# A change to a kernel

A Trainium2 kernel in Tile. Each change is traced through the code before it is run; then its result is given, and at the end why.

## The inputs

From the reference program:

~~~python
D_MODEL = 2048
BATCH = 1
SEQ = 512
DEPTH = 2
DEC_BATCH = 1
DEC_SEQ = 64
PAST_LEN = 128
CHUNK = 64
N_MIXERS = 2
N_A_LAYERS = (DEPTH + 1) // 2
N_B_LAYERS = DEPTH // 2
EPS = 1e-6
NEG_INF = -1e30
A_HEADS = 16
A_HEAD_DIM = D_MODEL // A_HEADS
A_WIDTH = A_HEADS * A_HEAD_DIM
A_LEFT_CHUNKS = 8
A_WINDOW = A_LEFT_CHUNKS * CHUNK
A_BAND = A_WINDOW + CHUNK
REL_CLIP = 128
A_SCALE = A_HEAD_DIM ** -0.5
B_HEADS = 16
B_NOPE = 128
B_ROPE = 64
B_V = 128
B_QK = B_NOPE + B_ROPE
B_Q_RANK = D_MODEL // 4
B_KV_RANK = 512
B_WIDTH = B_HEADS * B_V
B_IN = B_Q_RANK + B_KV_RANK + B_ROPE + B_WIDTH
B_SCALE = B_QK ** -0.5
ROPE_THETA = 10000.0
Q_BLOCK = 128
kernel_name = 'hybrid_chunkband_mla_streaming_step'
_drawn_inputs = setup_inputs
def setup_inputs(seed: int = 0) -> dict:
    key = jax.random.key(seed)
    ks = jax.random.split(key, 26)
    f32 = jnp.float32
    def nrm(k, shape, scale):
        return jax.random.normal(k, shape, f32) * scale
    def gain(k, shape):
        return 1.0 + 0.01 * jax.random.normal(k, shape, f32)
    a_cache = min(A_WINDOW, PAST_LEN)
    na, nb = N_A_LAYERS, N_B_LAYERS
    return {
        'x_prompt': nrm(ks[0], (BATCH, SEQ, D_MODEL), 1.0),
        'x_sample': nrm(ks[1], (DEC_BATCH, DEC_SEQ, D_MODEL), 1.0),
        'cache_a_k': nrm(ks[2], (na, DEC_BATCH, a_cache, A_HEADS, A_HEAD_DIM), 1.0),
        'cache_a_v': nrm(ks[3], (na, DEC_BATCH, a_cache, A_HEADS, A_HEAD_DIM), 1.0),
        'cache_b_ckv': nrm(ks[4], (nb, DEC_BATCH, PAST_LEN, B_KV_RANK), 1.0),
        'cache_b_krope': nrm(ks[5], (nb, DEC_BATCH, PAST_LEN, B_ROPE), 1.0),
        'a_ln': gain(ks[6], (na, D_MODEL)),
        'w_a_in': nrm(ks[7], (na, D_MODEL, 4 * A_WIDTH), D_MODEL ** -0.5),
        'a_q_norm': gain(ks[8], (na, A_HEAD_DIM)),
        'a_k_norm': gain(ks[9], (na, A_HEAD_DIM)),
        'a_rel_bias': nrm(ks[10], (na, A_HEADS, 2 * REL_CLIP + 1), 0.2),
        'w_a_out': nrm(ks[11], (na, A_WIDTH, D_MODEL), A_WIDTH ** -0.5),
        'b_ln': gain(ks[12], (nb, D_MODEL)),
        'w_b_in': nrm(ks[13], (nb, D_MODEL, B_IN), D_MODEL ** -0.5),
        'b_q_a_norm': gain(ks[14], (nb, B_Q_RANK)),
        'w_b_uq': nrm(ks[15], (nb, B_Q_RANK, B_HEADS * B_QK), B_Q_RANK ** -0.5),
        'b_kv_a_norm': gain(ks[16], (nb, B_KV_RANK)),
        'w_b_uk': nrm(ks[17], (nb, B_KV_RANK, B_HEADS * B_NOPE), B_KV_RANK ** -0.5),
        'w_b_uv': nrm(ks[18], (nb, B_KV_RANK, B_HEADS * B_V), B_KV_RANK ** -0.5),
        'b_q_nope_norm': gain(ks[19], (nb, B_NOPE)),
        'b_k_nope_norm': gain(ks[20], (nb, B_NOPE)),
        'b_q_rope_norm': gain(ks[21], (nb, B_ROPE)),
        'b_k_rope_norm': gain(ks[22], (nb, B_ROPE)),
        'w_b_out': nrm(ks[23], (nb, B_WIDTH, D_MODEL), B_WIDTH ** -0.5),
    }
def setup_inputs(seed=0):
    import zlib
    import numpy as np
    out = dict(_drawn_inputs(seed))
    spreads = {}
    factors = {'a_ln': 5.536,
     'a_q_norm': 8.0,
     'a_k_norm': 5.043,
     'a_rel_bias': 4.244,
     'b_ln': 5.72,
     'b_q_a_norm': 8.0,
     'b_kv_a_norm': 5.603,
     'b_q_nope_norm': 8.0,
     'b_k_nope_norm': 8.0,
     'b_q_rope_norm': 8.0,
     'b_k_rope_norm': 6.953,
     'cache_a_k': 8.0,
     'cache_a_v': 8.0}
    for name, (base, spread) in spreads.items():
        noise = np.random.default_rng([zlib.crc32(name.encode()), seed]).standard_normal(out[name].shape)
        drawn = base * np.exp(spread * noise) if base else spread * noise
        out[name] = __import__('jax').numpy.asarray(drawn.astype(out[name].dtype))
    for name, factor in factors.items():
        out[name] = (out[name] * factor).astype(out[name].dtype)
    return out
~~~

## The kernel

This version passes the check below. Parts that the changes do not touch are left out, as marked.

~~~python
import numpy as np
import concourse.bass as bass
import concourse.tile as tile
from concourse import mybir
F32 = mybir.dt.float32
F32R = mybir.dt.float32r
AF = mybir.ActivationFunctionType
ALU = mybir.AluOpType
P = 128
D = 2048
KT = 16
NS = 64
NP = 512
N = NS + NP
NC = 128
NK = NC + N
PK = NC + NS
H = 16
EPS = 1e-6
BIG = 1e30
HUGE = 3e38
A_SCALE = 128 ** -0.5
B_SCALE = 192 ** -0.5
WH = 512
G_LNA, G_LNB, G_CQ, G_CKV, G_AQ, G_AK, G_QN, G_KN, G_QR, G_KR = 0, 16, 32, 36, 40, 41, 42, 43, 44, 45
N_G = 46
class Order:
    def __init__(self, slots):
        self.now = 0.0
        self.free = {t: [0.0] * n for t, n in slots.items()}
        self.streams = []
        self.count = 0
    def spawn(self, rank, gen):
        self.streams.append([rank, self.count, gen, 0.0])
        self.count += 1
        self.streams.sort(key=lambda s: s[:2])
    def ready_at(self, w):
        if w is None:
            return 0.0
        if isinstance(w, str):
            return min(self.free[w])
        if callable(w):
            return 0.0 if w() else None
        return w
    def run(self):
        while self.streams:
            at = [(self.ready_at(s[3]), s) for s in self.streams]
            at = [(t, s) for t, s in at if t is not None]
            assert at, "streams wait for each other"
            go = next((s for t, s in at if t <= self.now), None)
            if go is None:
                self.now = min(t for t, _ in at)
                continue
            try:
                go[3] = next(go[2])
            except StopIteration:
                self.streams.remove(go)
    def take(self, tag):
        f = self.free[tag]
        f[f.index(min(f))] = float("inf")
    def give(self, tag, after):
        f = self.free[tag]
        f[f.index(float("inf"))] = self.now + after
class Weights:
    def __init__(self, load, parts, ahead):
        self.load, self.parts, self.ahead = load, list(parts), ahead
        self.next, self.got = 0, []
    def prefetch(self, n):
        while len(self.got) < n and self.next < len(self.parts):
            self.got.append(self.load(*self.parts[self.next]))
            self.next += 1
    def get(self, ahead=None):
        self.prefetch((self.ahead if ahead is None else ahead) + 1)
        return self.got.pop(0)
def build(tc, xT, wa_in, wa_out, wb_in, wuq, wuk, wuqr, wuv, wb_out, kcT, vc, ckvcT, krcT, gains, rtab,
          ident, cosT, sinT, yT, kT, vT, ckvT, krT):
    nc = tc.nc
    nc.scalar.preload_act_table_set("natural_log_exp_and_others")
    with tc.manual_schedule(engines={mybir.EngineType.PE}):
        encoder(tc, xT, wa_in, wa_out, wb_in, wuq, wuk, wuqr, wuv, wb_out, kcT, vc, ckvcT, krcT, gains, rtab,
                ident, cosT, sinT, yT, kT, vT, ckvT, krT)
def encoder(tc, xT, wa_in, wa_out, wb_in, wuq, wuk, wuqr, wuv, wb_out, kcT, vc, ckvcT, krcT, gains, rtab,
            ident, cosT, sinT, yT, kT, vT, ckvT, krT):
    nc = tc.nc
    ACT = nc.scalar
    V = nc.vector
    od_ = Order({"mm": 2, "st": 1, "x": 2})
    def pool(name, bufs=1, side="left", space=None):
        kw = dict(name=name, bufs=bufs)
        if space is None:
            kw["side"] = side
            kw["reuse_waits"] = "tile"
        else:
            kw["space"] = space
        g = tc.tile_pool(**kw)
        return g, g.__enter__()
    def close(g):
        g.__exit__(None, None, None)
    g_d, dram = pool("dram", space=bass.MemoryType.DRAM)
    g_p, psum = pool("psum", space=bass.MemoryType.PSUM)
    g_c, cp = pool("const")
    g_w, wp = pool("weights")
    x1d = dram.tile([D, N], F32, name="x1d")
    od = dram.tile([D, N], F32, name="od")
    qrd = dram.tile([D, N], F32, name="qrd")
    qd = dram.tile([D, N], F32, name="qd")
    def ps_of(tag, name):
        od_.take(tag)
        if tag == "x":
            return psum.tile([P, 512], F32, tag="x", bufs=2, name=name)
        return psum.tile([P, 2, 512], F32, tag=tag, bufs=2 if tag == "mm" else 1, name=name)
    def two(ap):
        return ap.rearrange("p (c n) -> p c n", c=2)
    def matmul(out, lhs, rhs, start, stop, **kw):
        n = rhs.shape[-1]
        if rhs.dtype == F32R:
            od_.now += (n / 2.4 + 3) / 1e3 if n >= 256 else 0.213
        else:
            od_.now += 4 * (n / 2.4 + 2) / 1e3
        nc.tensor.matmul(out, lhs, rhs, start=start, stop=stop, **kw)
    def transpose(out, in_):
        od_.now += 0.109 * in_.shape[-1] / P
        nc.tensor.transpose(out=out, in_=in_, identity=idt)
    idt = cp.tile([P, P], F32, name="idt")
    gn = cp.tile([P, N_G], F32, name="gn")
    nc.gpsimd.dma_start(gn, gains)
    nc.gpsimd.dma_start(idt, ident)
    ones = cp.tile([P, P], F32R, name="ones")
    V.memset(ones.bitcast(F32), 1.0)
    blk = cp.tile([P, P], F32R, name="blk")
    V.memset(blk.bitcast(F32), 0.0)
    V.memset(blk[0:64, 0:64].bitcast(F32), 1.0)
    V.memset(blk[64:128, 64:128].bitcast(F32), 1.0)
    gs = cp.tile([P, 8], F32, name="gs")
    epst = cp.tile([P, 1], F32, name="epst")
    V.memset(epst, EPS)
    onet = cp.tile([P, 1], F32, name="onet")
    V.memset(onet, 1.0)
    def gain(col, to, factor):
        V.tensor_scalar_mul(gs[:, to:to + 1], gn[:, col:col + 1], factor)
        return gs[:, to:to + 1]
    gaq = gain(G_AQ, 0, A_SCALE / 256)
    gak = gain(G_AK, 1, -1.0 / 256)
    gqn = gain(G_QN, 2, B_SCALE / 256)
    gkn = gain(G_KN, 3, -1.0 / 256)
    gqr = gain(G_QR, 4, B_SCALE / 128)
    gkr = gain(G_KR, 5, -1.0 / 128)
    gkva = cp.tile([P, 4], F32, name="gkva")
    V.tensor_scalar_mul(gkva, gn[:, G_CKV:G_CKV + 4], -1.0 / 1024)
    gcq = cp.tile([P, 4], F32, name="gcq")
    V.tensor_scalar_mul(gcq, gn[:, G_CQ:G_CQ + 4], -1.0 / 1024)
    def split(src, hi, lo):
        ACT.copy(hi, src)
        V.tensor_tensor(out=lo, in0=src, in1=hi.bitcast(F32), op=ALU.subtract)
    def split_g(src, col, hi, lo):
        ACT.activation(hi, src, AF.Identity, scale=col)
        V.scalar_tensor_tensor(out=lo, in0=src, scalar=col, in1=hi.bitcast(F32),
                               op0=ALU.mult, op1=ALU.subtract)
    def wload(src, name):
        raw = wp.tile([P, WH], F32, tag="wraw", bufs=WRAW, name=name + "r")
        hi = wp.tile([P, WH], F32R, tag="whi", bufs=WHL, name=name + "h")
        lo = wp.tile([P, WH], F32R, tag="wlo", bufs=WHL, name=name + "l")
        nc.sync.dma_start(raw if len(src.shape) == 2 else raw.rearrange("p (w n) -> p w n", w=src.shape[1]), src)
        split(raw, hi, lo)
        return hi, lo
    def parts_of(w2d, tiles, name, n=4):
        for m in tiles:
            for part in range(n):
                yield w2d[m * P:(m + 1) * P, part * WH:(part + 1) * WH], f"{name}{m}_{part}"
    def mm3(out, lhs, rhs, first, last):
        for j, (a, b) in enumerate(((0, 0), (0, 1), (1, 0))):
            for c in range(len(out)):
                matmul(out[c], lhs[a], rhs[c][b], start=first and j == 0, stop=last and j == 2)
    def proj(ps, ws, xs, width, nkt=KT):
        hh = width // 2
        for kt in range(nkt):
            if kt % 4 == 0:
                hi, lo = ws.get()
            s = slice(kt % 4 * P, kt % 4 * P + P)
            mm3([ps[:, c, :hh] for c in range(2)], (hi[:, s], lo[:, s]),
                [[x[:, c * hh:(c + 1) * hh] for x in xs[kt]] for c in range(2)], kt == 0, kt == nkt - 1)
            yield None
    def two_first(parts):
        parts = list(parts)
        return [parts[j // 2 + j % 2 * 4] for j in range(8)] + parts[8:]
    def both(pss, name, ws, xs, before):
        for m in range(2):
            yield "mm"
            pss.append(ps_of("mm", f"{name}{m}"))
        gens = [proj(ps, ws, xs, N) for ps in pss]
        for kt in range(KT):
            yield from before(kt)
            for g in gens[:1] if kt >= KT - 2 else gens:
                next(g)
                yield None
        yield from gens[1]
    def beside(gen, other, n):
        for j, w in enumerate(gen):
            yield w
            if j % n == 0:
                next(other, None)
    def block_operands(o, o2, pool, name):
        L, R = slice(0, 288), slice(288, 576)
        X = {1: [], 2: [], 3: [], 4: [], 5: [], 6: [], 7: []}
        for j in range(8):
            X[1].append([x[:, L] for x in o2[j]])
            X[2].append([x[:, L] for x in o2[j + 8]])
            X[3].append([x[:, R] for x in o2[j + 8]])
        def put(p, j, src):
            if p == 4:
                hi, lo = [x[:, R] for x in o2[j]]
            else:
                hi = pool.tile([P, 288], F32R, tag="T", bufs=48, name=f"{name}T{p}h{j}")
                lo = pool.tile([P, 288], F32R, tag="T", bufs=48, name=f"{name}T{p}l{j}")
            split(src, hi, lo)
            X[p].append((hi, lo))
        def less(out, a, b):
            V.tensor_tensor(out=out, in0=a, in1=b, op=ALU.subtract)
        def neither(out, a, b):
            V.scalar_tensor_tensor(out=out, in0=a, scalar=-1.0, in1=b, op0=ALU.mult, op1=ALU.subtract)
        def form():
            for j in range(8):
                a, b = o(j)
                less(a[:, L], a[:, L], a[:, R])
                put(5, j, a[:, L])
                less(a[:, R], b[:, R], a[:, R])
                put(7, j, a[:, R])
                neither(b[:, R], b[:, R], a[:, L])
                put(6, j, b[:, R])
                neither(b[:, L], b[:, L], b[:, R])
                late.append(b[:, L])
                yield None
        def last():
            for j in range(8):
                put(4, j, late[j])
        late = []
        return X, form(), last
    SEQ = 5, 1, 2, 6, 4, 7, 3
    def block_weights(w2d, pairs, raw_tile, sum_tile, name):
        def loads():
            for m1, m2 in pairs:
                S = {}
                def block(i, k, c):
                    m, part = (m1, m2)[i - 1], 2 * k - 2 + c
                    return w2d[m * P:(m + 1) * P, part * WH:(part + 1) * WH]
                def add(t, src):
                    nc.gpsimd.dma_start(t, src, accum_op=ALU.add)
                for p in SEQ:
                    for c in range(2):
                        n_ = f"{name}{m1}p{p}{c}"
                        if p == 5:
                            t = S[c] = sum_tile(n_)
                        elif p in (6, 3):
                            t = S[c]
                        else:
                            t = raw_tile(n_)
                        if p in (1, 7):
                            nc.sync.dma_start(t, block(1, 1, c))
                        elif p == 2:
                            nc.sync.dma_start(t, block(1, 2, c))
                        elif p == 4:
                            nc.sync.dma_start(t, block(2, 2, c))
                        elif p == 5:
                            nc.sync.dma_start(t, block(2, 1, c))
                        if p == 5:
                            add(t, block(2, 2, c))
                        elif p == 6:
                            add(t, block(1, 1, c))
                        elif p == 3:
                            add(t, block(1, 2, c))
                        elif p == 7:
                            add(t, block(2, 1, c))
                        yield t, n_
        raws = Ahead(loads(), LOADS)
        for _ in range(14 * len(pairs)):
            src, n_ = raws.get()
            hi = wp.tile([P, WH], F32R, tag="whi", bufs=WHL, name=n_ + "h")
            lo = wp.tile([P, WH], F32R, tag="wlo", bufs=WHL, name=n_ + "l")
            split(src, hi, lo)
            yield hi, lo
    class Ahead:
        def __init__(self, gen, n):
            self.gen, self.n, self.got = gen, n, []
        def fill(self, n):
            while len(self.got) < n:
                x = next(self.gen, None)
                if x is None:
                    break
                self.got.append(x)
        def get(self):
            self.fill(self.n + 1)
            return self.got.pop(0)
    def block_pairs(w2d, X, pairs, raw_tile, sum_tile, residual, out_tile, done, name):
        L, R = slice(0, 288), slice(288, 576)
        ws = Ahead(block_weights(w2d, pairs, raw_tile, sum_tile, name), WHL - 2)
        for m1, m2 in pairs:
            n_ = f"{name}{m1}"
            x1, x2 = residual(m1), residual(m2)
            y1, y2 = out_tile(m1), out_tile(m2)
            for p in SEQ:
                if p == 1:
                    yield "mm"
                    a = ps_of("mm", n_ + "a")[:, 0, :288]
                elif p in (5, 2, 4):
                    yield "x"
                    b = ps_of("x", f"{n_}p{p}")[:, :288]
                if p == 5:
                    c5 = b
                ps = a if p in (1, 6, 7) else c5 if p in (5, 3) else b
                for c in range(2):
                    hi, lo = ws.get()
                    for j in range(4):
                        s = slice(j * P, (j + 1) * P)
                        xh, xl = X[p][4 * c + j]
                        ends = c == 1 and j == 3
                        begins = p not in (6, 7, 3) and c == 0 and j == 0
                        matmul(ps, hi[:, s], xh, begins, False, skip_group_check=True)
                        matmul(ps, hi[:, s], xl, False, False, skip_group_check=True)
                        matmul(ps, lo[:, s], xh, False, ends, skip_group_check=True)
                        yield None
                with tc.high_priority():
                    if p == 7:
                        V.tensor_tensor(out=two(y2), in0=two(y2), in1=ps[:, None, :].to_broadcast((P, 2, 288)),
                                        op=ALU.subtract)
                    else:
                        y, h_, add, op = {5: (y2, R, x2, ALU.subtract), 1: (y1, L, x1, ALU.add),
                                          2: (y1, L, y1, ALU.add), 6: (y1, R, x1, ALU.add),
                                          4: (y2, L, x2, ALU.subtract), 3: (y1, R, y1, ALU.add)}[p]
                        V.tensor_tensor(out=y[:, h_], in0=add[:, h_], in1=ps, op=op)
# ... lines 330 to 335 left out
    def square_sum(acc, src, tp, w, first, name):
        if first:
            ACT.activation(acc, src, AF.Square)
            return
        sq = tp("s1", F32, name + "sq")[:, :w]
        ACT.activation(sq, src, AF.Square)
        V.tensor_tensor(out=acc, in0=acc, in1=sq, op=ALU.add)
    def col_sums(sq, tp, w, ones_ap, name, wait=2.0):
        s2 = tp("s2", F32R, name + "s2")[:, :w]
        s3 = tp("s3", F32R, name + "s3")[:, :w]
        split(sq, s2, s3)
        h = w // 2
        yield od_.now + wait
        yield "st"
        st = ps_of("st", name + "st")
        for j, s in enumerate((s2, s3)):
            for c in range(2):
                matmul(st[:, c, :h], ones_ap, s[:, c * h:(c + 1) * h], start=j == 0, stop=j == 1)
        return st, sq, s2
# ... lines 355 to 370 left out
    def squares(src, tp, w, ones_ap, name):
        sq = tp("s1", F32, name + "sq")[:, :w]
        ACT.activation(sq, src, AF.Square)
        return (yield from col_sums(sq, tp, w, ones_ap, name, L_SQ))
    def rnorm(sums, n, w, base=None, coef=None, keep=None):
# ... lines 376 to 379 left out
        if plain:
            ACT.activation(two(t), ms, AF.Ln, scale=1.0 / n, bias=epst[:, 0:1])
        else:
            if base is None:
                V.tensor_scalar_add(two(keep), ms, n * EPS)
                ms = two(keep)
            else:
                V.scalar_tensor_tensor(out=ms, in0=two(base), scalar=coef, in1=ms, op0=ALU.mult, op1=ALU.add)
            ACT.activation(two(t), ms, AF.Ln, scale=1.0 / n)
        ACT.activation(y, t, AF.Exp, scale=-0.5)
        y = y.bitcast(F32)
        ACT.activation(t, y, AF.Square)
        V.scalar_tensor_tensor(out=two(t), in0=ms, scalar=n * EPS if plain else 0.0, in1=two(t),
                               op0=ALU.add, op1=ALU.mult)
        od_.give("st", L_ST)
        V.scalar_tensor_tensor(out=t, in0=t, scalar=3.0 * n, in1=y, op0=ALU.subtract, op1=ALU.mult)
        return t
    def scaled(raw, col, z):
        V.scalar_tensor_tensor(out=raw, in0=raw, scalar=col, in1=z, op0=ALU.mult, op1=ALU.mult)
    def raw_of(ps, tp, w, name):
        raw = tp("raw", F32, name)[:, :w]
        ACT.copy(two(raw), ps[:, :, :w // 2])
        od_.give("mm", L_M)
        return raw
    def gate(ps, rs, dst, tp, name):
        V.tensor_tensor(out=two(dst), in0=ps, in1=two(rs), op=ALU.mult)
        u = tp("s1", F32, name + "u")[:, :N]
        ACT.activation(u, dst, AF.Abs)
        ACT.activation(u, u, AF.Exp, scale=-1.0)
        ACT.activation(u, u, AF.Ln, bias=onet[:, 0:1])
        V.scalar_tensor_tensor(out=u, in0=dst, scalar=0.0, in1=u, op0=ALU.min, op1=ALU.subtract)
        ACT.activation(u, u, AF.Exp)
        V.tensor_tensor(out=dst, in0=dst, in1=u, op=ALU.mult)
    def softmax(s_ps, w, nb, pp, name):
        pr = pp.tile([P, 512], F32, tag="P", bufs=2, name=name + "P")[:, :w]
        sm = pp.tile([P, 4], F32, tag="sm", bufs=4, name=name + "sm")
        V.tensor_tensor_reduce(out=pr, in0=s_ps, in1=nb, op0=ALU.add, op1=ALU.min, scale=1.0,
                               scalar=HUGE, accum_out=sm[:, 0:1])
        od_.give("x", L_X)
        ACT.activation(pr, pr, AF.Exp, bias=sm[:, 0:1], scale=-1.0, accum_out=sm[:, 1:2])
        V.reciprocal(sm[:, 2:3], sm[:, 1:2])
        V.tensor_scalar_mul(pr, pr, sm[:, 2:3])
        return pr
    def attention(score, scored, tailing, nb, nbs, pt, late, pp, name):
        pr, done = {}, {}
        def s_tile(i):
            yield "x"
            s = ps_of("x", f"{name}s{i}")
            if i < 0:
                score(s[:, :256], 0, 0, 256)
                with tc.high_priority():
                    pr[i] = softmax(s[:, :PK], PK, nbs, pp, name + "s")
            else:
                w = (i + 1) * P
                score(s[:, :max(w, 256)], NS + i * P, PK, max(w, 256))
# ... lines 435 to 437 left out
        def t_tile(i):
# ... lines 439 to 441 left out
            if i < 0:
                transpose(tps[:, :P], pr[i][:, :P])
                transpose(tps[:NS, P:2 * P], pr[i][:, P:PK])
                pts = pp.tile([P, 2 * NS], F32, tag="pts", bufs=1, name=name + "pts")
# ... lines 446 to 448 left out
                pr[i] = pts
            else:
                for kt in range(i + 1):
                    transpose(tps[:, kt * P:(kt + 1) * P], pr[i][:, kt * P:(kt + 1) * P])
# ... lines 453 to 458 left out
        def o_tile(i):
# ... lines 460 to 465 left out
            if i < 0:
                matmul(o[:, :NS], vcache, pr[i][:, :NS], start=True, stop=False)
                matmul(o[:, :NS], vnew, pr[i][:NS, NS:], start=False, stop=True)
                c, n = 0, NS
            else:
                for kt in range(4):
                    q0 = min(kt, 2)
# ... lines 473 to 489 left out
    def make_pt(pp):
        pt = []
        for x in "hl":
            t = pp.tile([P, 13, P], F32R, name="pt" + x)
            V.memset(t[:, 11, :].bitcast(F32), 0.0)
            pt.append(t)
        return pt
    g_t1, t1 = pool("t1")
    g_o, op_ = pool("oa")
    g_at, ap_ = pool("atta", side="right")
    def tpa(tag, dt, name):
        return ap_.tile([P, N], dt, tag=tag, bufs={"acc": 1, "s1": S1A, "s2": S2A, "s3": S3A, "raw": 3}.get(tag, 2), name=name)
# ... lines 502 to 506 left out
    def load_x(kt):
        x = op_.tile([P, N], F32, tag="o", bufs=16, name=f"x{kt}")
        xs.append(x)
        nc.sync.dma_start(x, xT[kt * P:(kt + 1) * P, :])
        hi = t1.tile([P, N], F32R, tag="hl", bufs=32, name=f"hh{kt}")
        lo = t1.tile([P, N], F32R, tag="hl", bufs=32, name=f"hl{kt}")
        split_g(x, gn[:, G_LNA + kt:G_LNA + kt + 1], hi, lo)
        h.append((hi, lo))
# ... lines 515 to 517 left out
    EX = ap_.tile([P, N], F32, name="EX")
    rs = ap_.tile([P, N], F32, name="rs")
    ptA = make_pt(ap_)
    nbA = []
    for i in range(2):
        t = ap_.tile([P, 512], F32, name=f"nbA{i}")
# ... lines 524 to 527 left out
    def stats_a(acc):
        st = yield from col_sums(acc, tpa, N, ones, "lna", L_LN)
        z = rnorm(st, D, N, keep=EX)
        V.tensor_scalar_mul(rs, z, -0.5 / D)
        state["ln"] = od_.now + L_RS
    def head_a(hd):
        n_ = f"a{hd}"
        got = {}
        def qk_chain(which, ps):
            col = gak if which else gaq
            raw = raw_of(ps, tpa, N, f"{n_}raw{which}")
            if which:
                kc = ap_.tile([P, NC], F32, tag="kc", bufs=2, name=n_ + "kc")
                nc.sync.dma_start(kc, kcT[hd * P:(hd + 1) * P, :])
            yield lambda: state["ln"]
            st = yield from halves(raw, tpa, N, f"{n_}{which}")
# ... lines 544 to 547 left out
            if which == 0:
                hi = ap_.tile([P, N], F32R, tag="qh", bufs=1, name=n_ + "qh")
                lo = ap_.tile([P, N], F32R, tag="ql", bufs=1, name=n_ + "ql")
                split(raw, hi, lo)
            else:
                nc.gpsimd.dma_start(kT[hd * P:(hd + 1) * P, :], raw)
                hi = ap_.tile([P, NK], F32R, tag="kh", bufs=1, name=n_ + "kh")
                lo = ap_.tile([P, NK], F32R, tag="kl", bufs=1, name=n_ + "kl")
# ... lines 556 to 559 left out
        def v_chain(pss, tag):
            yield lambda: state["ln"]
            vt = tpa("raw", F32, n_ + "vt")
            for j, ps in enumerate(pss):
# ... lines 564 to 566 left out
                od_.give(tag, L_M)
            nc.gpsimd.dma_start(vT[hd * P:(hd + 1) * P, :], vt)
            vs = ap_.tile([P, 2, P], F32, tag="vs", bufs=2, name=n_ + "vs")
            nc.sync.dma_start(vs[:, 0, :], vc[hd * P:(hd + 1) * P, :])
            yield max(od_.now, state["ln"]) + 2.0
            yield "x"
# ... lines 573 to 580 left out
            vh = ap_.tile([P, 512], F32R, tag="vh", bufs=1, name=n_ + "vh")
            vl = ap_.tile([P, 512], F32R, tag="vl", bufs=1, name=n_ + "vl")
# ... lines 583 to 585 left out
        def g_chain(ps):
            sg = op_.tile([P, N], F32, tag="o", bufs=16, name=n_ + "sg")
            if hd == 0:
                ACT.copy(two(sg), ps)
                od_.give("st", L_M)
                ps = two(sg)
            yield lambda: state["ln"]
            gate(ps, rs, sg, tpa, n_)
            if hd > 0:
                od_.give("mm", L_M)
            got["g"] = sg, max(od_.now, state["ln"]) + L_G
        def bias():
            T = ap_.tile([P, 256], F32, tag="T", bufs=2, name=n_ + "T")
            nc.sync.dma_start(T, rtab[hd * P:(hd + 1) * P, :])
            nb = nbA[hd % 2]
            nbs = ap_.tile([P, PK], F32, tag="nbs", bufs=1, name=n_ + "nbs")
            V.tensor_scalar(out=nb[:, 256:], in0=T, scalar1=T[:, 0:1], scalar2=-1.0,
                            op0=ALU.subtract, op1=ALU.mult)
            V.tensor_copy(nbs, nb[:, 256:256 + PK])
            V.memset(nb[0:64, 448:], BIG)
            return nb, nbs
# ... lines 607 to 610 left out
            def score(out, q0, k0, n):
                mm3([out], (qh[:, q0:q0 + P], ql[:, q0:q0 + P]), [(kh[:, k0:k0 + n], kl[:, k0:k0 + n])],
                    True, True)
            def scored():
                state["scored"] = hd
            def late():
                if "v" not in got or "g" not in got:
                    return None
                vh, vl, vs = got["v"]
                return ([lambda kt, t=t: t[:, kt * P:(kt + 1) * P] for t in (vh, vl)],
                        vs[:, 0, :], vs[:NS, 1, :], got["g"])
            yield from attention(score, scored, lambda: None, nb, nbs, ptA, late, ap_, n_)
            oA[hd] = got["g"][0]
        od_.spawn(0, attend())
        if hd == 0:
            pq, pk, pg = (ps_of(tag, f"{n_}p{x}") for tag, x in (("mm", "q"), ("mm", "k"), ("st", "g")))
            pv = [ps_of("x", f"{n_}pv{c}") for c in range(2)]
            outs = [[p[:, c, :288] for c in range(2)] for p in (pq, pk)] + [[p[:, :288] for p in pv]]
            outs.append([pg[:, c, :288] for c in range(2)])
            acc = tpa("acc", F32, "lna_acc")
            for kt in range(KT):
                hi, lo = ws.get(3)
                for w in range(4):
                    s = slice(w * P, (w + 1) * P)
                    mm3(outs[w], (hi[:, s], lo[:, s]), [[x[:, c * 288:(c + 1) * 288] for x in h[kt]] for c in range(2)],
                        kt == 0, kt == KT - 1)
                yield None
                if kt + 4 < KT:
                    load_x(kt + 4)
                square_sum(acc, xs[kt], tpa, N, kt == 0, f"lna{kt}")
            od_.spawn(1, qk_chain(0, pq))
            od_.spawn(1, qk_chain(1, pk))
            od_.spawn(1, v_chain([p[:, None, :288] for p in pv], "x"))
            od_.spawn(1, g_chain(pg[:, :, :288]))
            od_.spawn(1, stats_a(acc))
            return
        for which in range(4):
            yield "mm"
            ps = ps_of("mm", f"{n_}p{which}")
            yield from proj(ps, ws, h, N)
            if which < 2:
                od_.spawn(1, qk_chain(which, ps))
            elif which == 2:
                od_.spawn(1, v_chain([ps[:, :, :288]], "mm"))
            else:
                od_.spawn(1, g_chain(ps[:, :, :288]))
    oA = [None] * H
    def layer_a():
        for hd in range(H):
            yield from head_a(hd)
        state["in"] = True
    def heads_a(kt):
        for j in range(kt, min(kt + 3, H)):
            if o2[j] is None:
                if j > kt and oA[j] is None:
                    break
                yield lambda: oA[j] is not None
                hi = t1.tile([P, N], F32R, tag="hl", bufs=32, name=f"oh{j}")
                lo = t1.tile([P, N], F32R, tag="hl", bufs=32, name=f"ol{j}")
                split(oA[j], hi, lo)
                o2[j] = hi, lo
    wo = Weights(wload, two_first(parts_of(wa_out, range(4), "wao")), 3)
    first = []
    def out_first_a():
        yield lambda: state["in"]
        yield from both(first, "ao", wo, o2, heads_a)
    od_.spawn(5, layer_a())
    od_.spawn(6, out_first_a())
    od_.run()
    close(g_at)
    g_T, Tp = pool("blocksa", side="right")
    X, form_a, last_a = block_operands(lambda j: (oA[j], oA[j + 8]), o2, Tp, "ao")
    g_ao, aop = pool("aout", side="right")
    def tpo(tag, dt, name):
        return aop.tile([P, N], dt, tag=tag, bufs=1 if tag in ("s1", "acc") else 2, name=name)
    acc = tpo("acc", F32, "lnb_acc")
    def raw_a(name):
        return op_.tile([P, WH], F32, tag="o", bufs=16, name=name)
    def residual_a(m):
        xr = tpo("xr", F32, f"xr{m}")
        nc.sync.dma_start(xr, xT[m * P:(m + 1) * P, :])
        return xr
    def done_a(m, x1):
        nc.gpsimd.dma_start(x1d[m * P:(m + 1) * P, :], x1)
        square_sum(acc, x1, tpo, N, m == 0, f"lnb{m}")
    def out_a():
        for m in range(4):
            xr = residual_a(m)
            if m < 2:
                ps = first[m]
            else:
                yield "mm"
                ps = ps_of("mm", f"ao{m}")
                yield from beside(proj(ps, wo, o2, N), form_a, 4)
            x1 = tpo("x1", F32, f"x1_{m}")
            V.tensor_tensor(out=two(x1), in0=ps[:, :, :288], in1=two(xr), op=ALU.add)
            od_.give("mm", L_M)
            done_a(m, x1)
        last_a()
        yield from block_pairs(wa_out, X, [(m, m + 1) for m in range(4, KT, 2)], raw_a, raw_a, residual_a,
                               lambda m: tpo("x1", F32, f"x1_{m}"), done_a, "ao")
    od_.spawn(5, out_a())
    od_.run()
    close(g_o)
    close(g_t1)
    g_b, bp = pool("keepb")
    rs = bp.tile([P, N], F32, name="rsb")
    ckv = [(bp.tile([P, NK], F32R, name=f"ckvh{m}"), bp.tile([P, NK], F32R, name=f"ckvl{m}")) for m in range(4)]
    KR = (bp.tile([P, NK], F32R, name="KRh"), bp.tile([P, NK], F32R, name="KRl"))
    sh_b, sl_b = (bp.tile([P, N], F32R, tag="sg", bufs=SGB, name=f"lnb_s{j}") for j in range(2))
    split(acc, sh_b, sl_b)
    close(g_ao)
    close(g_T)
    g_x1, x1p = pool("x1", side="right")
    g_l, lp = pool("lat")
    g_r, lrp = pool("latraw")
    def tpl(tag, dt, name):
        if tag == "raw":
            return lrp.tile([P, N], dt, tag=tag, bufs=RAWB, name=name)
        bufs = {"s1": SB, "s2": SB, "s3": S3}.get(tag, 1)
        return lp.tile([P, N], dt, tag=tag, bufs=bufs, name=name)
    h = []
    for m in range(KT):
        x1 = tpl("raw", F32, f"bx{m}")
        nc.sync.dma_start(x1, x1d[m * P:(m + 1) * P, :])
        hi = x1p.tile([P, N], F32R, tag="x1", bufs=32, name=f"bh{m}")
        lo = x1p.tile([P, N], F32R, tag="x1", bufs=32, name=f"bl{m}")
        split_g(x1, gn[:, G_LNB + m:G_LNB + m + 1], hi, lo)
        h.append((hi, lo))
    cq = [(lp.tile([P, N], F32R, name=f"cqh{m}"), lp.tile([P, N], F32R, name=f"cql{m}")) for m in range(4)]
    EX = lp.tile([P, N], F32, name="EXb")
    cos = lp.tile([P, N], F32, name="cos")
    sin = lp.tile([P, N], F32, name="sin")
    nc.gpsimd.dma_start(cos, cosT)
    nc.gpsimd.dma_start(sin, sinT)
    flag = {"ln": False, "cq": False, "ckv": 0, "scored": -1, "gates": 0, "heads": 0, "rot": 0, "prepared": 0, "tail": -1}
    gates, heads, vals = {}, {}, {}
    raws = []
    def stats_b():
        yield od_.now + L_LB
        yield "st"
        st = ps_of("st", "lnb_st")
        for j, s in enumerate((sh_b, sl_b)):
            for c in range(2):
                matmul(st[:, c, :288], ones, s[:, c * 288:(c + 1) * 288], start=j == 0, stop=j == 1)
        z = rnorm((st, lp.tile([P, N], F32, tag="s1", bufs=SB, name="lnb_t"), sl_b), D, N, keep=EX)
        V.tensor_scalar_mul(rs, z, -0.5 / D)
        flag["ln"] = True
    def rope(x, name):
        sw = tpl("sw", F32, name + "sw")
        for j in range(4):
            i = j ^ 1
            nc.sync.dma_start(sw[j * 32:(j + 1) * 32, :], x[i * 32:(i + 1) * 32, :])
        V.tensor_tensor(out=x, in0=x, in1=cos, op=ALU.mult)
        V.tensor_tensor(out=sw, in0=sw, in1=sin, op=ALU.mult)
        V.tensor_tensor(out=x, in0=x, in1=sw, op=ALU.add)
    cq_acc = lp.tile([P, N], F32, name="cq_acc")
    ckv_acc = lp.tile([P, N], F32, name="ckv_acc")
    def q_latent(m, ps):
        raw = raw_of(ps, tpl, N, f"cqraw{m}")
        raws.append(raw)
        square_sum(cq_acc, raw, tpl, N, m == 0, f"cq{m}")
        if m < 3:
            return
        mine = raws[:]
        raws.clear()
        yield lambda: flag["ln"]
        st = yield from col_sums(cq_acc, tpl, N, ones, "cq", 6.0)
        z = rnorm(st, 512, N, base=EX, coef=512 * EPS / D)
        for j in range(4):
            scaled(mine[j], gcq[:, j:j + 1], z)
            split(mine[j], *cq[j])
        yield od_.now + L_CQ
        flag["cq"] = True
    def kv_latent(m, ps):
        raw = raw_of(ps, tpl, N, f"ckvraw{m}")
        raws.append(raw)
        square_sum(ckv_acc, raw, tpl, N, m == 0, f"ckv{m}")
        cc = lp.tile([P, NC], F32, tag="cc", bufs=1, name=f"cc{m}")
        nc.sync.dma_start(cc, ckvcT[m * P:(m + 1) * P, :])
        split(cc, ckv[m][0][:, :NC], ckv[m][1][:, :NC])
        if m < 3:
            return
        st = yield from col_sums(ckv_acc, tpl, N, ones, "ckv", 6.0)
        z = rnorm(st, 512, N, base=EX, coef=512 * EPS / D)
        for j in range(4):
            scaled(raws[j], gkva[:, j:j + 1], z)
            nc.gpsimd.dma_start(ckvT[j * P:(j + 1) * P, :], raws[j])
            split(raws[j], ckv[j][0][:, NC:], ckv[j][1][:, NC:])
    def rotary_key(ps):
        raw = raw_of(ps, tpl, N, "krraw")
        st = yield from squares(raw, tpl, N, blk, "kr")
        scaled(raw, gkr, rnorm(st, 64, N, base=EX, coef=64 * EPS / D))
        rope(raw, "kr")
        nc.gpsimd.dma_start(krT, raw[:64, :])
        split(raw, KR[0][:, NC:], KR[1][:, NC:])
        cc = lp.tile([P, NC], F32, tag="cc", bufs=1, name="krc")
        nc.sync.dma_start(cc, krcT)
        split(cc, KR[0][:, :NC], KR[1][:, :NC])
    def gate_of(hd, ps, tp):
        yield lambda: flag["ln"]
        sg = bp.tile([P, N], F32, tag="sg", bufs=SGB, name=f"g{hd}sg")
        gate(ps[:, :, :288], rs, sg, tp, f"g{hd}")
        od_.give("mm", L_M)
        gates[hd] = sg, od_.now + L_G
    def latents():
        ws = Weights(wload, parts_of(wb_in, LAT, "wb"), LAHEAD)
        for m in LAT:
            yield "mm"
            ps = ps_of("mm", f"lat{m}")
            yield from proj(ps, ws, h, N)
            od_.spawn(1, q_latent(m, ps) if m < 4 else kv_latent(m - 4, ps) if m < 8 else rotary_key(ps)
                      if m == 8 else gate_of(m - 9, ps, tpl))
    def queries():
        order = []
        for pr in range(8):
            order += parts_of(wuqr, [pr], "wr", 1)
            order += parts_of(wuq, [2 * pr, 2 * pr + 1], "wq", 1)
        wr = Weights(wload, order, 1)
        wr.prefetch(1)
        yield lambda: flag["cq"]
        for n in range(24):
            pr, j = n // 3, n % 3
            yield lambda: flag["rot"] >= n - DEEP
            yield "mm"
            ps = ps_of("mm", f"u{n}")
            yield from proj(ps, wr, cq, N, 4)
            od_.spawn(1, query_chain(2 * pr + j - 1, ps) if j else rotary_chain(pr, ps))
    def query_chain(hd, ps):
        n_ = f"q{hd}"
        raw = raw_of(ps, tpl, N, n_ + "raw")
        st = yield from squares(raw, tpl, N, ones, n_)
        scaled(raw, gqn, rnorm(st, P, N))
        nc.gpsimd.dma_start(qd[hd * P:(hd + 1) * P, :], raw)
        yield od_.now + L_CH
        flag["rot"] += 1
    def rotary_chain(pr, ps):
        n_ = f"r{pr}"
        raw = raw_of(ps, tpl, N, n_ + "raw")
        st = yield from squares(raw, tpl, N, blk, n_)
        scaled(raw, gqr, rnorm(st, 64, N))
        rope(raw, n_)
        hi = tpl("qrh", F32R, n_ + "hi")
        lo = tpl("qrl", F32R, n_ + "lo")
        split(raw, hi, lo)
        for j in range(2):
            a = slice(j * 64, j * 64 + 64)
            r0 = (2 * pr + j) * P
            nc.sync.dma_start(qrd[r0:r0 + 64, :], hi[a, :].bitcast(F32))
            nc.sync.dma_start(qrd[r0 + 64:r0 + 128, :], lo[a, :].bitcast(F32))
        yield od_.now + L_CH
        flag["rot"] += 1
    od_.spawn(0, stats_b())
    od_.spawn(5, latents())
    od_.spawn(3, queries())
    od_.run()
    close(g_r)
    close(g_l)
    g_h, hp = pool("headsb")
    def tph(tag, dt, name):
        return hp.tile([P, NK], dt, tag=tag, bufs={"s1": S1H, "s2": S2H, "s3": 1}.get(tag, 2), name=name)
    mask = hp.tile([P, 512], F32, name="mask")
    V.memset(mask, 0.0)
    V.memset(mask[0:64, 448:], BIG)
    ptB = make_pt(hp)
    o2, since = [None] * H, [0.0] * H
    def gates_b():
        ws = Weights(wload, parts_of(wb_in, range(11, 25), "wb"), 1)
        for hd in range(2, H):
            yield lambda: flag["heads"] >= hd - GA
            yield "mm"
            ps = ps_of("mm", f"g{hd}")
            for _ in proj(ps, ws, h, N):
                flag["gates"] += hd == H - 1
                yield None
            yield lambda: flag["heads"] >= hd - SGB + 1
            od_.spawn(2, gate_of(hd, ps, tph))
    def prepare():
        order = []
        for hd in range(H):
            order += parts_of(wuk, [hd], "wk", 1)
            if hd % 2 == 0:
                order += parts_of(wuv, [hd // 2], "wv", 2)
        ws = Weights(wload, order, 1)
        for hd in range(H):
            yield lambda: flag["scored"] >= hd - 2
            yield "mm"
            ps = ps_of("mm", f"b{hd}k")
            yield from proj(ps, ws, ckv, NK, 4)
            od_.spawn(1, key_chain(hd, ps))
            if hd % 2 == 0:
                yield lambda: flag["heads"] >= hd - VA
                yield from values_of(hd // 2, [ws.get(), ws.get(0)])
    def values_of(pr, w):
        n_ = f"v{pr}"
        VH = hp.tile([P, 4, 256], F32R, tag="VH", bufs=2, name=n_ + "VH")
        VL = hp.tile([P, 4, 256], F32R, tag="VL", bufs=2, name=n_ + "VL")
        VS = hp.tile([P, 2, 256], F32, tag="VS", bufs=2, name=n_ + "VS")
        for blkset in ((0, 128), (192, 320, 448, 576)):
            yield "mm"
            ps = ps_of("mm", f"{n_}v{len(blkset)}")
            pv = ps.rearrange("p a (b n) -> p (a b) n", n=256)
            for j, t0 in enumerate(blkset):
                for kt in range(4):
                    mm3([pv[:, j, :]], [x[:, t0:t0 + P] for x in ckv[kt]],
                        [[x[:, kt % 2 * 256:(kt % 2 + 1) * 256] for x in w[kt // 2]]], kt == 0, kt == 3)
                    yield None
            with tc.high_priority():
                if len(blkset) == 2:
                    ACT.copy(VS[:, 0, :], pv[:, 0, :])
                    V.tensor_copy(VS[:NS, 1, :], pv[:NS, 1, :])
                else:
                    split(pv, VH, VL)
            od_.give("mm", L_V)
        vals[pr] = VH, VL, VS
    got = {}
    def key_chain(hd, ps):
        n_ = f"b{hd}k"
        raw = raw_of(ps, tph, NK, n_ + "raw")
        st = yield from halves(raw, tph, NK, n_)
        t0 = od_.now
        scaled(raw, gkn, rnorm(st, P, NK))
        yield lambda: flag["scored"] >= hd - 1
        hi = hp.tile([P, NK], F32R, tag="kh", bufs=1, name=n_ + "h")
        lo = hp.tile([P, NK], F32R, tag="kl", bufs=1, name=n_ + "l")
        split(raw, hi, lo)
        yield max(t0 + L_RN, od_.now + L_SP)
        got[hd, 1] = hi, lo
    def fetch():
        for hd in range(H):
            n_ = f"b{hd}q"
            raw = hp.tile([P, N], F32, tag="qf", bufs=1, name=n_ + "f")
            nc.gpsimd.dma_start(raw, qd[hd * P:(hd + 1) * P, :])
            yield lambda: flag["scored"] >= hd - 1
            qr = hp.tile([P, N], F32R, tag="QR", bufs=1, name=n_ + "QR")
            nc.gpsimd.dma_start(qr, qrd[hd * P:(hd + 1) * P, :])
            hi = hp.tile([P, N], F32R, tag="qh", bufs=1, name=n_ + "h")
            lo = hp.tile([P, N], F32R, tag="ql", bufs=1, name=n_ + "l")
            split(raw, hi, lo)
            yield od_.now + L_SP
            got[hd, 0] = hi, lo, qr
    def attend_one(hd):
        yield lambda: (hd, 0) in got and (hd, 1) in got and flag["tail"] >= hd - 1
        yield from attend(hd)
    def attend(hd):
        n_ = f"b{hd}"
        (qh, ql, qr), (kh, kl) = got[hd, 0], got[hd, 1]
        def score(out, q0, k0, n):
            mm3([out], (qh[:, q0:q0 + P], ql[:, q0:q0 + P]), [(kh[:, k0:k0 + n], kl[:, k0:k0 + n])], True, False)
            matmul(out, qr[:, q0:q0 + P], KR[0][:, k0:k0 + n], start=False, stop=False)
            matmul(out, qr[:, q0:q0 + P], KR[1][:, k0:k0 + n], start=False, stop=True)
        def scored():
            flag["scored"] = hd
        def tailing():
            flag["tail"] = hd
        def late():
            if hd // 2 not in vals or hd not in gates:
                return None
            VH, VL, VS = vals[hd // 2]
            c0 = (hd % 2) * P
            return ([lambda kt, t=t: t[:, kt, c0:c0 + P] for t in (VH, VL)], VS[:, 0, c0:c0 + P],
                    VS[:NS, 1, c0:c0 + P], gates[hd])
        yield from attention(score, scored, tailing, mask, mask[:, :PK], ptB, late, hp, n_)
        flag["heads"] = hd + 1
        sg = gates[hd][0]
        nc.gpsimd.dma_start(od[hd * P:(hd + 1) * P, :], sg)
        if hd >= H - DIRECT:
            yield lambda: flag["gates"] == KT and o2[hd - 1] is not None
            out_split(hd, sg)
    def out_split(kt, o):
        hi = x1p.tile([P, N], F32R, tag="x1", bufs=32, name=f"boh{kt}")
        lo = x1p.tile([P, N], F32R, tag="x1", bufs=32, name=f"bol{kt}")
        split(o, hi, lo)
        o2[kt] = hi, lo
        since[kt] = od_.now
    def reload(kt):
        o = tph("s1", F32, f"bo{kt}")[:, :N]
        nc.sync.dma_start(o, od[kt * P:(kt + 1) * P, :])
        out_split(kt, o)
    def reloads():
        for j in range(H - DIRECT):
            yield lambda: flag["gates"] > j and flag["heads"] > j
            reload(j)
            yield od_.now + L_RE
    def heads_in(kt):
        yield lambda: o2[kt] is not None
        yield since[kt] + 4.0
    wo = Weights(wload, two_first(parts_of(wb_out, range(4), "wbo")), 3)
    first = []
    def out_first():
        yield lambda: flag["gates"] == KT
        yield from both(first, "bo", wo, o2, heads_in)
# ... lines 1003 to 1009 left out
    od_.run()
    close(g_h)
    close(g_b)
    g_bo, bo = pool("bout")
    def raw_b(name):
        return bo.tile([P, WH], F32, tag="o", bufs=16, name=name)
    def residual_b(m):
        xr = bo.tile([P, N], F32, tag="xr", bufs=2, name=f"bxr{m}")
        nc.sync.dma_start(xr, x1d[m * P:(m + 1) * P, :])
        return xr
    def out_tile_b(m):
        return bo.tile([P, N], F32, tag="y", bufs=2, name=f"by{m}")
    def done_b(m, y):
        nc.gpsimd.dma_start(yT[m * P:(m + 1) * P, :], y)
    def pair_b(j):
        t = []
        for kt in (j, j + 8):
            t.append(bo.tile([P, N], F32, tag="o", bufs=16, name=f"bf{kt}"))
            nc.gpsimd.dma_start(t[-1], od[kt * P:(kt + 1) * P, :])
        return t
    oB = Ahead((pair_b(j) for j in range(8)), 5)
    X, form_b, last_b = block_operands(lambda j: oB.get(), o2, bo, "bo")
    def out_b():
        for m in range(4):
            xr = residual_b(m)
            if m < 2:
                ps = first[m]
            else:
                yield "mm"
                ps = ps_of("mm", f"bo{m}")
# ... lines 1040 to 1048 left out
    od_.run()
    close(g_bo)
    close(g_x1)
    for g in (g_w, g_c, g_p, g_d):
        close(g)
L_G, L_CQ, L_M, L_V, L_LN, L_HA, L_LB = 5.8, 10.0, 1.5, 5.0, 5.0, 8.0, 4.0
ATT = "t0 s2 t1 s3 o-1 t2 t3"
DIRECT, GA, WRAW, WHL, SGB, DEEP, VA, LOADS = 2, 2, 3, 5, 2, 2, 2, 3
LAT = (0, 1, 2, 3, 8, 4, 5, 6, 7, 9, 10)
LAHEAD = 1
RAWB, SB, S1H, S2H, S3 = 7, 4, 3, 1, 1
S1A, S2A, S3A, L_RS = 3, 2, 1, 5.0
L_SQ, L_RN, L_SP, L_X, L_SM, L_T, L_RE, L_CH, L_ST = 7.0, 11.5, 4.6, 2.3, 3.5, 2.9, 1.2, 4.0, 4.0
_OUTS = [("yT", (D, N)), ("kT", (D, N)), ("vT", (D, N)), ("ckvT", (512, N)), ("krT", (64, N))]
def lay_out(x_prompt, x_sample, cache_a_k, cache_a_v, cache_b_ckv, cache_b_krope, a_ln, w_a_in, a_q_norm, a_k_norm,
# ... lines 1064 to 1066 left out
    def tiles(w, width=P):
        k, m = w.shape
        return c(np.asarray(w).reshape(k // P, P, m // width, width).transpose(2, 1, 0, 3).reshape(
            m // width * P, k // P * width))
# ... lines 1071 to 1085 left out
    f["krcT"] = c(np.tile(np.asarray(cache_b_krope)[0, 0].T, (2, 1)))
    def cols(v):
        return np.asarray(v)[0].reshape(-1, P).T
    def twice(v):
        return np.tile(np.asarray(v)[0], 2)[:, None]
# ... lines 1091 to 1104 left out
def kernel(**inputs):
# ... lines 1106 to 1109 left out
    args = {k: nc.dram_tensor(k, a.shape, F32, kind="ExternalInput").ap() for k, a in arrays.items()}
    for k, s in _OUTS:
        args[k] = nc.dram_tensor(k, s, F32, kind="ExternalOutput").ap()
# ... lines 1113 to 1115 left out
    def tok(a):
        return np.ascontiguousarray(a[:, :NS].T)[None], np.ascontiguousarray(a[:, NS:].T)[None]
# ... lines 1118 to 1122 left out
    def heads(a):
        return a.reshape(1, 1, a.shape[1], H, P)
    return yp, ys, heads(kp), heads(vp), cp[None], rp[None], heads(ks), heads(vs), cs[None], rs[None]
~~~

## The check

Each version is built for the chip and then run in the instruction-level simulator with its race detector on. The run must end, and the outputs must be finite and agree with the reference within bounds. A version can fail by a data race, a semaphore race, a deadlock, NaN or inf, wrong values, a read of memory that it has not written, or a refusal by the build. The simulator fills memory that was never written with NaN and refuses most reads of bytes that still belong to an earlier tile. Tile gives a tile its slot at its first write; tiles of one tag take their slots in the order in which the code first writes them, while other ready work may be reordered; a deadlock over slots is found when the kernel is built.

## Change 1, to the kernel above

~~~diff
--- before.py
+++ after.py
@@ -210,8 +210,8 @@
             if p == 4:
                 hi, lo = [x[:, R] for x in o2[j]]
             else:
-                hi = pool.tile([P, 288], F32R, tag="T", bufs=48, name=f"{name}T{p}h{j}")
-                lo = pool.tile([P, 288], F32R, tag="T", bufs=48, name=f"{name}T{p}l{j}")
+                hi = pool.tile([P, 288], F32R, tag=f"T{p}", bufs=16, name=f"{name}T{p}h{j}")
+                lo = pool.tile([P, 288], F32R, tag=f"T{p}", bufs=16, name=f"{name}T{p}l{j}")
             split(src, hi, lo)
             X[p].append((hi, lo))
         def less(out, a, b):
@@ -723,16 +723,20 @@
     close(g_T)
     g_x1, x1p = pool("x1", side="right")
     g_l, lp = pool("lat")
-    g_r, lrp = pool("latraw")
+    g_r0, lr0 = pool("latraw0")
+    g_r1, lr1 = pool("latraw1")
+    turn = [-1]
     def tpl(tag, dt, name):
         if tag == "raw":
-            return lrp.tile([P, N], dt, tag=tag, bufs=RAWB, name=name)
+            turn[0] += 1
+            k = turn[0] % RAWB
+            return (lr1 if k < 3 else lr0).tile([P, N], dt, tag=f"raw{k}", bufs=1, name=name)
         bufs = {"s1": SB, "s2": SB, "s3": S3}.get(tag, 1)
         return lp.tile([P, N], dt, tag=tag, bufs=bufs, name=name)
     h = []
     for m in range(KT):
         x1 = tpl("raw", F32, f"bx{m}")
-        nc.sync.dma_start(x1, x1d[m * P:(m + 1) * P, :])
+        nc.gpsimd.dma_start(x1, x1d[m * P:(m + 1) * P, :])
         hi = x1p.tile([P, N], F32R, tag="x1", bufs=32, name=f"bh{m}")
         lo = x1p.tile([P, N], F32R, tag="x1", bufs=32, name=f"bl{m}")
         split_g(x1, gn[:, G_LNB + m:G_LNB + m + 1], hi, lo)
@@ -864,7 +868,8 @@
     od_.spawn(5, latents())
     od_.spawn(3, queries())
     od_.run()
-    close(g_r)
+    close(g_r1)
+    close(g_r0)
     close(g_l)
     g_h, hp = pool("headsb")
     def tph(tag, dt, name):
~~~

### Trace

1. The diff, hunk by hunk.
 - `put` in `block_operands`: the one tag "T" with 48 slots becomes `T{p}` with 16 slots each. Tiles stay [128, 288] F32R.
 - `tpl`: pool "latraw" with tag "raw" and `bufs=RAWB` (7) becomes two pools, `lr0` and `lr1`. Each call of `tpl("raw", ...)` advances `turn[0]` and takes tag `raw{k}`, k = turn % 7, `bufs=1`. k 0 to 2 live in `lr1`, k 3 to 6 in `lr0`.
 - The load of `bx{m}` moves from the sync queue to the gpsimd queue.
 - The closing becomes `g_r1`, `g_r0`, `g_l`.

2. Tags T{p}. Which p reach the allocating branch? `form` calls `put` with 5, 7 and 6; `last` calls it with 4, which takes `o2[j]`. So there are three tags, each with 8 trips of a hi and a lo: 16 tiles in 16 slots. 3 × 16 = 48 matches the old count, so bytes are equal and no slot is ever reused. This holds in both layers, since each opens its own pool.

3. Load on gpsimd. `x1d` is a DRAM tile written by `done_a` through `nc.gpsimd.dma_start(x1d[...], x1)`. Sharing a queue does not order this write and read on its own: the Trainium skill's page on DMA says that a DMA that reads what an earlier one wrote must wait for its completion semaphore. `x1d` comes from `dram.tile`, so the dependence is tracked and the wait is generated. Plain fp32 to fp32 is legal from gpsimd.

4. Pools. Does the space grow? Seven [128, 576] F32 tiles are 7 × 2304 bytes before and after. The order of closing is the reverse of opening: `g_r0`, `g_r1` opened, `g_r1`, `g_r0` closed, then `g_l`.

5. Rotation, first trips. Turns 0 to 15 go to `bx0`..`bx15`. `bx7` takes `raw0` after `bx0`, which is released by `split_g` of m = 0, already emitted. Each later load waits only on a split that needs no PE work from further on. Nothing blocks here.

6. Rotation, the q latents. `LAT` begins 0, 1, 2, 3, 8. `cqraw0`..`cqraw3` take turns 16 to 19, k = 2, 3, 4, 5; the previous holders are `bx9`..`bx12`, done after their splits. `krraw` takes turn 20, k = 6. The four cq raws are held until the m = 3 chain does `split(mine[j], *cq[j])`. One `proj` of a latent is 16 × 6 matmuls at (288/2.4 + 3)/1000 = 0.123, about 11.8 µs on `od_.now`. The cq chain waits 6.0 in `col_sums`, so it is emitted inside m = 8's projection. The cq raws have their last readers in the code before `krraw` is even taken.

7. What differs in kind? Under one tag of 7, a new tile may take whichever slot is free. Under seven tags of 1, the tile of turn t must have exactly the slot of turn t − 7. So the question is whether any raw stays live over seven later `tpl("raw")` calls. The candidates are the ckv raws: `kv_latent` appends to `raws` and returns for m < 3; the readers `scaled(raws[j], ...)`, the `ckvT` DMA and `split` come only in the m = 3 call, after the projections of LAT entries 4, 5, 6 and 7.

8. Who else takes raws in that time? `queries` has rank 3 and `latents` rank 5; `spawn` sorts by rank and `run` takes the first ready stream, so queries go ahead. They start when `flag["cq"]` is set, `L_CQ` = 10 after the cq chain: taking the end of m = 3's projection as 0, about 16. Each query projection is 4 × 6 × 0.123 = 2.95 µs, and its chain calls `raw_of`, one raw each, 24 in all.

9. The clock by hand. m = 8 ends near 12 and m = 4 begins. n = 0 runs 16.4 to 19.4; "mm" comes back after `L_M` = 1.5; n = 1 runs about 21 to 24, n = 2 about 25.4 to 28.3. n = 3 needs `flag["rot"] >= 1`: rotary chain 0 waits `L_SQ` = 7, then `L_CH` = 4, about 30.5. n = 4 runs about 35 to 38. m = 4 has only the gaps, and finishes about 39. So turns 21 to 25 are n = 0..4 and `ckvraw0` is turn 26, k = 5. Those five raws reuse the slots of `bx14`, `bx15` and the finished cq raws 0 to 2, so nothing is stuck yet.

10. The middle trip. m = 5, 6 and 7 still need 35.4 µs of PE time. Queries arrive every 4.5 to 5 µs and leave the latents about a third of the time, so m = 5 alone spans some 30 µs and six or seven queries. Turn 33, k = 5 again, is then the raw of a query near n = 10 or 11, while `ckvraw0` is live and m = 6 and m = 7 have not been projected. Is this sensitive to the estimate? Even at 8 µs per query, the 35.4 µs stretch to about 57 µs, with seven queries and three ckv raws: ten allocations where seven are enough. If `ckvraw3` itself were the seventh, it would need the release that its own chain gives.

11. Does it block, or merely delay? The copy `ACT.copy(two(raw), ps[:, :, :w // 2])` of that query waits for `raw5`. `raw5` is released only after `scaled`, the DMA and `split` of `ckvraw0`, which need `rnorm` of the ckv sums, and those need the matmuls of m = 7. The PE is under `manual_schedule`, so it follows code order. "mm" has two PSUM slots: the current latent holds one and the blocked query the other. `od_` knows nothing of raw slots; `od_.give("mm", L_M)` is plain bookkeeping, so the next query's matmuls are emitted into the query's slot. They wait for the blocked copy, and m = 7's matmuls stand behind them on the PE. The ring closes: copy, `raw5`, ckv chain, m = 7's matmuls, the next query's matmuls, copy.

12. Did the old version avoid this? It held at most four ckv raws, and the `DEEP` = 2 bound keeps about three query raws alive: seven slots, any of which can serve. A freed query slot served the next query, so the long-lived ckv raws did not matter. The constant agrees with this account.

13. Left-out lines: part of `rnorm` is not shown; the ring uses only its printed dependence on `ms`. The other hidden bodies are not on this path.

14. Weighing. The T tags, the moved load and the closing order all close. The fixed rotation of the raw tiles makes a query copy wait for a ckv raw whose release lies later in PE order; this depends on the emission order, which is fixed by `Order`, not on run-time timing. The forecast is a cycle over slots, met when the kernel is built.

Verdict before the run: it deadlocks (chance of passing: 7 in 100).

### Result

The version deadlocked.

~~~text
DeadlockException: Deadlock detected!
Tile q6raw_14983 (needed by I-14984, InstTensorCopy from kernel.py::401) is waiting for a slot of tag 'raw4' of pool 'latraw0' (bufs=1); all of that tag's slots are held by ckvraw0_14482.
Tile wq9_0h_15180 (needed by I-15183, InstTensorCopy from kernel.py::153) is waiting for a slot of tag 'whi' of pool 'weights' (bufs=5); all of that tag's slots are held by wb6_0h_14866, wb6_1h_15074, wb6_2h_15155, wq8_0h_15111, wr4_0h_15008.
Tile wq10_0r_15332 (needed by I-15335, InstDMACopy from kernel.py::163) is waiting for a slot of tag 'wraw' of pool 'weights' (bufs=3); all of that tag's slots are held by wb6_3r_15301, wq9_0r_15179, wr5_0r_15263.
If the tiles on a line above must be live at the same time, raise bufs= for their tag or give some of them another tag.
  line 1118, in kernel: with tile.TileContext(nc) as tc:
~~~

## Trying a fix

Steps 7 to 11 found this ring. `ckvraw0` took turn 25, slot `raw4`, after `krraw` and queries n = 0 to 3; `q6raw`, n = 10, took turn 32, again `raw4`. Step 9's turn 26 is one late. The `whi` and `wraw` lines are the queue behind it.

~~~diff
--- before.py
+++ after.py
@@ -731,5 +731,6 @@
             turn[0] += 1
             k = turn[0] % RAWB
-            return (lr1 if k < 3 else lr0).tile([P, N], dt, tag=f"raw{k}", bufs=1, name=name)
+            held = name.startswith(("cqraw", "ckvraw")) or name.startswith("bx") and k >= 3
+            return (lr0 if held else lr1).tile([P, N], dt, tag="raw", bufs=RAWB - 3 if held else 3, name=name)
         bufs = {"s1": SB, "s2": SB, "s3": S3}.get(tag, 1)
         return lp.tile([P, N], dt, tag=tag, bufs=bufs, name=name)
~~~

The four `ckvraw` tiles get `lr0`'s four slots after the `cqraw` tiles are done. Queries share three slots in `lr1`; `DEEP` = 2 leaves at most two earlier chains unfinished, so the third slot is free or freed by code already emitted. The total stays seven tiles. The risk is `krraw` still held when n = 2 copies near 28; its chain should be emitted near 19 to 24. No later reader then remains, so a pass is likely. Chance of passing: 90 in 100.

The patched version passed the check.

The run confirms that the slot ring is gone and that no race, wrong value or unwritten read follows; it was made in the simulator and not on a chip. It does not test the estimate that the chain of `krraw` is emitted "near 19 to 24", nor any hunk alone. The patch cures the fault. It keeps both pools but gives up the rotation over seven single slots, and a query raw can no longer take a free slot of `lr0`. No other printed place needs mending.

## Why change 1 failed

The rule comes from the code and the message: a tile under a tag of one slot waits for the last use of exactly the tile before it, however many neighbouring slots are free. If that last use stands behind the waiting work in the PE's code order, no order of the instructions exists. Before the change one tag of `RAWB` slots protected these lines, since any slot that a finished query freed served the next one and the four `ckvraw` tiles could stay live.

On a chip. The build stops while the instructions are being ordered, so no program exists and nothing reaches a chip.

The trace in hindsight. Step 7 decided it: a fixed rotation of seven single slots against ckv raws held until the last latent. The cause is the real one.

Step 9 is false: "turns 21 to 25 are n = 0..4 and `ckvraw0` is turn 26, k = 5". The message puts it on `raw4`, so turn 25, after n = 0 to 3. Step 10 is false: "Turn 33, k = 5 again"; the colliding turn is 32, k = 4, which is n = 10, inside its "n = 10 or 11". Step 11's `raw5` should read `raw4`.

Step 11 has "the next query's matmuls" wait for the blocked copy. That would be n = 11, but its `wq7_0h` is not among the held `whi` tiles although it was first written before `wr4_0h`, so those matmuls had been issued. The held `wr4_0h` makes n = 12 the likelier waiter, and the exact ring on the PE stays inferred. The T tags and the moved load stand unchanged in the patched version, which passed.

To carry over. When one tag of n slots is split into n tags of one slot taken in rotation, look for a tile that outlives n later allocations, and ask whether its release stands behind the waiting allocation in a fixed engine order.
